# A change to a kernel

A Trainium2 kernel in raw Bass. Each change is traced through the code before it is run; then its result is given, and at the end why.

## The inputs

From the reference program:

~~~python
D_MODEL = 1024
BATCH = 1
SEQ = 256
DEPTH = 2
DEC_BATCH = 8
DEC_SEQ = 4
PAST_LEN = 1024
PAGE_SIZE = 128
HEAD_DIM = 64
ROT_DIM = HEAD_DIM // 4
ROPE_THETA = 500000.0
NORM_EPS = 1e-6
SCALE = HEAD_DIM ** -0.5
NEG_INF = -1e30
TINY = 1e-30
FORCE = 1e9
DIL_PATTERNS = ((128, 1), (512, 4), (2048, 16))
N_DIL = len(DIL_PATTERNS)
A_HEADS = 8
A_KV = 2
A_REP = A_HEADS // A_KV
A_WIDTH = A_HEADS * HEAD_DIM
A_QBLOCK = 128
B_WIDTH = D_MODEL // 2
CONV_W = 3
C_HEADS = 8
C_KV = 2
C_REP = C_HEADS // C_KV
C_WIDTH = C_HEADS * HEAD_DIM
CMP_LEN = 32
CMP_STRIDE = 16
CMP_HIDDEN = 2 * HEAD_DIM
SLC_BLOCK = 64
SLC_TOP = 16
WIN_C = 512
BAND = 128
C_QBLOCK = 64
N_NSA_ROWS = 4
N_BRANCH = 3
IN_NAMES = tuple(n for n, _ in IN_SPLITS)
IN_OFFSETS = tuple(int(v) for v in np.cumsum([w for _, w in IN_SPLITS])[:-1])
N_IN = sum(w for _, w in IN_SPLITS)
kernel_name = 'hybrid_dilated_conv_nsa_decoder_step'
~~~

The reference program's inputs, by name, type and shape:

~~~text
x_prompt: float32 [1, 256, 1024]
x_sample: float32 [8, 4, 1024]
cache_dil1_kv: float32 [2, 8, 128, 2, 2, 64]
cache_dil4_kv: float32 [2, 8, 512, 2, 2, 64]
cache_dil16_kv: float32 [2, 8, 1024, 2, 2, 64]
cache_win_kv: float32 [2, 8, 512, 2, 2, 64]
state_conv: float32 [2, 8, 2, 512]
cache_nsa_kv: float32 [2, 80, 128, 4, 2, 64]
page_table: int32 [8, 8]
norm_g: float32 [2, 1024]
w_in: float32 [2, 1024, 9752]
conv_w: float32 [2, 3, 512]
cmp_pe_k: float32 [2, 32, 64]
cmp_pe_v: float32 [2, 32, 64]
cmp_wk1: float32 [2, 2048, 128]
cmp_wk2: float32 [2, 128, 64]
cmp_wv1: float32 [2, 2048, 128]
cmp_wv2: float32 [2, 128, 64]
w_up_a: float32 [2, 512, 1024]
w_up_b: float32 [2, 512, 1024]
w_up_c: float32 [2, 512, 1024]
w_out: float32 [2, 1024, 1024]
final_norm_g: float32 [1024]
~~~

## The kernel

This version passes the check below. Parts that the changes do not touch are left out, as marked.

~~~python
import concourse.bass as bass
from concourse import mybir
import collections
import itertools
import numpy as np
FP32 = mybir.dt.float32
BF16 = mybir.dt.bfloat16
I32 = mybir.dt.int32
R32 = mybir.dt.float32r
ALU = mybir.AluOpType
ACT = mybir.ActivationFunctionType
AX = mybir.AxisListType
P = 128
D_MODEL = 1024
KT = D_MODEL // P
DEPTH = 2
SEQ = 256
REQ = 8
NEW = 4
NS = REQ * NEW
T = SEQ + NS
# ... lines 22 to 28 stand in the diff
HD = 64
HALF_ROT = 8
THETA = 500000.0
KV = 2
REP = 4
HEADS = KV * REP
# ... lines 35 to 43 left out
NCS = (PAST - CMP_LEN) // CMP_STRIDE + 1
NBLK = PAST // SLC
NPH = (REQ * PAGES * 5) // 4
D1, D4, D16, WIN = 128, 512, 1024, 512
K16 = D16 // 16 * NEW
HB = 2
RB = REQ // HB
PARTS = (P, P, NS)
TOK0 = (0, P, 2 * P)
G_TOK = 7
KEYED = ("d1", "d4", "d16", "win", "slc")
NK = len(KEYED)
VW = NK * P
VCOL = {n: P * i for i, n in enumerate(KEYED)}
A_TYPES = ("d1", "d4", "d16")
STEP = 4
CLASS = SEQ // STEP
# ... lines 61 to 63 left out
TILES = [("k", t) for t in KEYED] + [("cmp", 0), ("cmp", 1)] + [("q", t, r) for t in range(4) for r in range(REP)] + \
        [("v", t) for t in KEYED]
V_SLC = TILES.index(("v", "slc"))
V_FIRST, K_SLC = TILES.index(("v", "d1")), TILES.index(("k", "slc"))
# ... lines 68 to 82 left out
    at, out = 0, {}
# ... lines 84 to 88 left out
    layer = 0
def of_layer(key, layer):
    return (Now.layer if layer is None else layer, key)
class Signal:
    def __init__(self, nc, name, keys, by=1):
        self.sem, self.by, self.name = nc.alloc_semaphore(name), by, name
        self.place = {k: i + 1 for i, k in enumerate(keys)}
        assert len(self.place) == len(keys), name
        self.raised = 0
    def inc(self, key, layer=None):
        self.raised += 1
        assert self.place[of_layer(key, layer)] == self.raised, (self.name, key)
        return self.sem, self.by
    def at(self, key, layer=None):
        return self.sem, self.by * self.place[of_layer(key, layer)]
class Ring:
    def __init__(self, nc, name, keys, n, by=1, parts=lambda key: 1, free=True, first=0, given=(), restart=False,
# ... lines 106 to 108 left out
        self.full = [nc.alloc_semaphore(f"{name}{b}_full") for b in range(n)]
        self.free = [nc.alloc_semaphore(f"{name}{b}_free") for b in range(n)] if free else None
        self.released = set()
        self.slot, self.nth, self.fills, self.last = {}, {}, {}, {}
# ... lines 113 to 121 left out
    def buf(self, key, layer=None):
        return self.slot[of_layer(key, layer)]
    def fill(self, key, layer=None):
        return self.full[self.buf(key, layer)], self.by
    def is_full(self, key, layer=None):
        return self.full[self.buf(key, layer)], self.by * self.fills[of_layer(key, layer)]
    def release(self, key):
        k = of_layer(key, None)
        assert k not in self.released, k
        self.released.add(k)
        return self.free[self.slot[k]], 1
    def is_free(self, key):
        return self.free[self.buf(key)], self.nth[of_layer(key, None)] - 1
    def is_used(self, key, layer=None):
        return self.free[self.buf(key, layer)], self.nth[of_layer(key, layer)]
    def before(self, key):
        return self.last[of_layer(key, None)]
def wait(eng, sem_value):
    if sem_value[1] > 0:
        eng.wait_ge(*sem_value)
def by_class(z):
    lead = " ".join("pqr"[0:len(z.shape) - 1])
    return z.rearrange(f"{lead} (m c) -> {lead} c m", c=STEP)
# ... lines 145 to 159 left out
def steps(layer):
# ... lines 161 to 167 left out
    for i in range(len(TILES)):
# ... lines 169 to 171 left out
        if i == 0 and layer:
            out += [of_tile("split", 2), of_tile("round", 3), of_tile("split", 3), ("root",), ("rots",)]
        elif 0 < i < 4:
            out += tile_splits(*({2: (6,), 3: (7,)}, {1: (4, 5), 2: (6,), 3: (7,)})[layer].get(i, ()))
        elif i:
            if (layer, i) == (0, 4):
# ... lines 178 to 184 stand in the diff
                out.append((kind, NORM_AT[z]))
        if i in ROPE_AT:
            out.append(("rope",) + ROPE_AT[i])
        if i == TILES.index(("cmp", 1)):
            out.append(("pairs",))
    units, feats = prompt_units(), list(FEATS)
    out += [("vturn", 1), ("vturn", 2), ("gc",), ("score", units[0]), ("vturn", 3), ("vturn", 0)]
# ... lines 192 to 195 left out
    def ahead(kind):
        return [(kind, ("feat", n // 4), n % 4) for n in itertools.islice(coming[kind], 1)]
    pieces = [(hb, kind, bp, lh) for hb in range(HB) for kind in range(2) for bp in range(2) for lh in range(2)]
# ... lines 199 to 205 stand in the diff
        if i:
            out.append(("score", u))
        out += {14: [("pv", units[12])], 15: [("pv", units[13])]}.get(i, [])
# ... lines 209 to 211 left out
        out += [("exp", u)] + next_feat() + second("round") + late + [("scale", u)] + second("split") + [("gct",)] * (i == 0)
# ... lines 213 to 282 left out
    for layer in range(DEPTH):
# ... lines 284 to 291 left out
def trunk_program(nc, a, o):
    ALL = program_steps()
    STEPS = [s for layer, s in ALL if layer == 0]
    LAYERS = range(DEPTH)
# ... lines 296 to 312 left out
    ident = sb("ident", [P, P])
# ... lines 314 to 336 left out
    v_prompt = kvp[:, 0:2 * VW].rearrange("p (t n) -> p t n", t=2)
    v_new, v_stack = kvp[0:NS, 3968:3968 + VW], kvp[0:3 * NS, 3968:3968 + P]
# ... lines 339 to 346 left out
    g_hid, g_hidp, g_hidt = [old[:, 2820 + 64 * i:2820 + 64 * i + 2 * KV * NCP] for i in range(3)]
    w_gc = sb("w_gc", [P, KT, 32])
    gct = sb("gct", [P, 3, 24])
# ... lines 350 to 360 stand in the diff
    qTC = sb("qTC", [P, REP, SEQ])
    kT = sb("kT", [P, NK, SEQ])
    ktf = kT[:, :, :].rearrange("p t n -> p (t n)")
    kcr, kct = ktf[:, 0:256], ktf[:, 256:512]
    kTn = sb("kTn", [P, NK, NS])
# ... lines 366 to 381 left out
    rnB, total = short[:, KT * T:(KT + 1) * T], short[:, (KT + 1) * T:(KT + 1) * T + 3 * P]
# ... lines 383 to 401 left out
    ysb = old[:, 1874:1874 + n_ext]
    ustate = sb("ustate", [P, WT, 2 + REQ * 2])
# ... lines 404 to 409 stand in the diff
    w2 = sb("w2", [P, 2, HD])
    pe_c = sb("pe_c", [P, 2, 16])
    pe_b = sb("pe_b", [P, 2])
    kcz = sb("kcz", [P, KV, 32])
    PTc = [sb(f"PTc{hb}", [P, P]) for hb in range(HB)]
    small = sb("small", [P, 256])
    def col(at, n=1):
        return small[:, at:at + n]
    rn, eps = col(0, 3), col(3)
    rn_class, rn_tile = col(44, STEP), col(48, 2)
# ... lines 420 to 430 left out
    least, which, hitv, dropv = col(173), col(174), col(176, 16), col(192, 16)
    sgt = sb("sgt", [P, HB, 3, HEADS])
    ps = [nc.alloc_psum_tensor(f"bank{i}", [P, 512], FP32) for i in range(8)]
# ... lines 434 to 437 left out
    for layer, s in ALL:
# ... lines 439 to 441 left out
        elif k in ("proj", "gc", "feat", "gkc", "kc", "vc", "gate", "up", "down", "imp", "impsum") and not in_turn_bank(s):
# ... lines 443 to 463 left out
    PJ = Ring(nc, "proj_bank", pj_keys, 2)
    TR = Ring(nc, "turn_bank", tr_keys, 2)
# ... lines 466 to 468 left out
    pj = lambda k: ps[PJ.buf(k)]
    tr = lambda k: ps[2 + TR.buf(k)]
# ... lines 471 to 487 left out
    for hb in range(HB):
# ... lines 489 to 501 left out
    def bigb(k, big=big):
        if k in up_keys:
            return big[2][:, 2048 * UW.buf(k):2048 * (UW.buf(k) + 1)]
        return big[ring_of(k).buf(k)][:, :]
# ... lines 506 to 523 left out
    def split_part(z, k, q):
        n = z.shape[1] // 4
        return z[:, n * q:n * (q + 1)]
# ... lines 527 to 534 left out
    page_keys = sum([both("cmp", which, hb) for hb in range(HB) for which in range(2)], []) + both("slc", 0, 0) + \
        both("slc", 0, 1) + both("slc", 1, 0) + both("slc", 1, 1)
    PAGE_PLACES = [paged[0], paged[1], big[0]]
    PAGE_SLOTS = {("cmp", 0, 0): 1, ("cmp", 1, 0): 0, ("cmp", 0, 1): 1, ("cmp", 1, 1): 0, ("slc", 0, 0): 2,
# ... lines 539 to 546 stand in the diff
    def page_parts(piece):
        hb, kind, bp, lh = piece
        low = piece_rows(paged_r[PAGE_SLOTS[("cmp", kind, hb)]], piece)
        high = page_high[PIECES.index(piece) % 2].rearrange("p (m n) -> p m n", m=16)
        return [z.rearrange("p m (l n) -> p m l n", l=4) for z in (high, low)]
    def piece_rows(z, piece):
        _, _, bp, lh = piece
        rows = z[:, 2048 * bp:2048 * (bp + 1)].rearrange("p (m n) -> p m n", m=16)
# ... lines 555 to 561 left out
    sig = lambda name, keys, by=1: Signal(nc, name, layered(keys), by)
# ... lines 563 to 568 left out
    inverted = Signal(nc, "norm_factor_ready", all_of("root"))
# ... lines 570 to 605 left out
    dchain = nc.alloc_semaphore("dve_link")
    stored, stored_new = nc.alloc_semaphore("prompt_stored"), nc.alloc_semaphore("new_stored")
    copied = nc.alloc_semaphore("caches_copied")
    x_in = [nc.alloc_semaphore(f"x{i}_in") for i in range(KT // 2)]
    first_rounded, first_split = (Signal(nc, "first_rows_" + z, all_of("first")) for z in ("rounded", "split"))
    FIRST_ROWS = ((0, 1), (1, 2), (2, 3), (3, 4), (4, 6), (6, 8))
    first_in = [nc.alloc_semaphore(f"first_rows{i}_in") for i in range(len(FIRST_ROWS))]
# ... lines 613 to 622 stand in the diff
    tanhs = [s for s in STEPS if s[0] == "gate" or (s[0] == "feat" and s[1][0] == "z")]
    tanh_slot = {s: i % 4 for i, s in enumerate(tanhs)}
    def tanh_free(s):
# ... lines 626 to 628 left out
        before = tanhs[i - 4]
# ... lines 630 to 647 left out
        before = PTR.before(key)
        return pt_used(*before) if before else (None, 0)
    def big_used(layer, key):
        kind = key[0]
# ... lines 652 to 664 left out
        kind, which, hb, h = key
# ... lines 666 to 678 left out
    SMASKED = {"d4": [(0, 0, D4, "sd4", 0, "A", 0)], "mix": [(S_MIX, 0, MIX, "smix%d", 0, "A", 1)],
               "win": [(S_WIN, 0, WIN, "swin", 0, "win", 0)], "cmp": [(S_CMP, 0, NCS, "smisc%d", 2 * NS, "cmp", 0)],
               "new": [(S_WNEW, 0, NS, "smisc%d", 0, "win", 1), (S_SNEW, NS, NS, "smisc%d", NS, "slc", 2)]}
    def conv_window(y):
        return y[:, SEQ + 2:SEQ + 2 + 6 * REQ].rearrange("p (b t) -> p b t", t=6)
    CONSTS = [(rot_c[:, :], a["rot_c"]), (rot_s[:, :], a["rot_s"]), (ident[:, :], a["ident"])]
    LATE = [(page_no[:, :], a["page_table"]), (identb[:, :], a["identb"]), (masks[:, :], a["masks"]),
            (blk_c[:, :], a["blk_c"]), (blk_s[:, :], a["blk_s"]), (overlap[:, :], a["overlap"]), (group_sum[:, :], a["group_sum"]),
            (same_q[:, :], a["same_q"]), (pick[:, :, :], a["pick"]), (row_head[:, :], a["row_head"]),
# ... lines 688 to 696 stand in the diff
            queue.wait_ge(*big_used(Now.layer, split_keys[which - 2]))
        elif key[0:3] == ("slc", 0, 0):
            queue.wait_ge(*big_used(Now.layer, ("kA", 1)))
        elif key[0:3] == ("slc", 1, 0):
# ... lines 701 to 703 left out
        for i in page_share(key, z):
            b, g = divmod(i, PAGES)
            src = a["pool"][Now.layer, bass.ds(numbers[hb][i], 1), :, which + 2 * (kind == "slc"), :]
            queue.dma_start(request_pages(key, b)[:, g, :], src.rearrange("a p n -> (a p) n")).then_inc(*PG[z].fill(key))
    with nc.Block() as block:
        @block.sync
        def _(sp):
            Now.layer = 0
            def load_x(i):
                sp.dma_start(x[:, 2 * i:2 * i + 2, :], a["x"][:, 2 * i:2 * i + 2, :]).then_inc(x_in[i], 16)
            def load_first(i):
                cols = slice(512 * FIRST_ROWS[i][0], 512 * FIRST_ROWS[i][1])
                sp.dma_start(bigb(("tok", 0))[:, cols], a["w_first"][:, cols]).then_inc(first_in[i], 16)
# ... lines 717 to 730 left out
            for dst, src in CONSTS:
                sp.dma_start(dst, src).then_inc(const_in, 16)
            for layer in LAYERS:
# ... lines 734 to 739 stand in the diff
                    src = old[layer, b, NEW:n, :].rearrange("n c -> (n c)").rearrange("(s e) -> s e", s=16)
                    dst = new[layer, b, 0:n - NEW, :].rearrange("n c -> (n c)").rearrange("(s e) -> s e", s=16)
                    sp.dma_start(dst, src).then_inc(copied, 16)
                for key in loads:
                    if (layer, key) == (0, ("feat", 0)):
                        numbers = page_numbers(sp, 1)
                    at_key = {("vA", 0): both("cmp", 0, 0), ("kA", 1): both("cmp", 1, 0), ("vA", 1): both("cmp", 0, 1),
                              ("win", 1): both("cmp", 1, 1),
                              ("gate", 0, 0): both("slc", 0, 0) + both("slc", 0, 1) + [("slc", 1, 0, 0)],
                              ("up", 0, 0): [("slc", 1, 0, 1)] + both("slc", 1, 1)}
# ... lines 750 to 757 stand in the diff
                        sp.wait_ge(*pages_used(layer, ("slc", 1, 0, 1)))
                        sp.dma_start(x[:, :, :], a["x"] if layer == 0 else x_kept).then_inc(x_back, 16)
                    for user in place_used_by(layer, key):
                        sp.wait_ge(*big_used(*user))
# ... lines 762 to 772 left out
                    if kind == "tok":
                        dst, src = buf[:, :], a["w_tok"][layer, key[1]]
                    elif kind == "feat":
                        dst, src = buf[:, :], a["w_feat"][layer, key[1]]
                    elif kind == "kA":
                        dst, src = buf[:, 0:RB * 896], a["k_a"][layer, key[1]]
                    elif kind == "vA":
                        dst, src = buf[:, 0:RB * 896], a["v_a"][layer, key[1]]
                    elif kind == "win":
                        dst, src = buf[:, :], a["kv_win"][layer, key[1]]
                    elif kind == "gate":
                        dst, src = buf[:, :], a["w_gate"][layer, key[1], key[2]]
                    elif kind == "up":
                        dst, src = buf, a["w_up"][layer, key[1], key[2]]
# ... lines 787 to 793 stand in the diff
                        while layer_loads:
                            sp.dma_start(*layer_loads.pop(0)).then_inc(layer_in.sem, 16)
                    if key == ("feat", 5):
                        sp.wait_ge(*SC.is_full(("score", ("A", 1, REP - 1), KV - 1)))
                        sp.dma_start(long[:, :], a["w1"][layer]).then_inc(*w1_in.inc("all"))
# ... lines 799 to 804 left out
            for i in range(KT // 2):
                sp.wait_ge(y_ready, i + 1)
                sp.dma_start(o["y"][:, 2 * i:2 * i + 2, :], xnT[:, 2 * i:2 * i + 2, :]).then_inc(y_out, 16)
            sp.wait_ge(copied, 16 * DEPTH * len(copies))
            sp.wait_ge(y_out, 16 * (KT // 2))
        @block.gpsimd
        def _(pool):
            pool.wait_ge(*BIG.is_full(("tok", 2), 0))
            for dst, src in LATE:
                pool.dma_start(dst, src).then_inc(late_in, 16)
            numbers = page_numbers(pool, 0)
            def store(dst, src, done=stored_new):
                pool.dma_start(dst, src).then_inc(done, 16)
                return 1
            n_stores, n_new = 0, 0
            for layer, s in ALL:
                Now.layer = layer
                k = s[0]
                if (layer, s) == (1, ("root",)):
                    pool.wait_ge(*PJ.is_used(("down", 1, 3), 0))
                    pool.dma_start(x_kept, x[:, :, :]).then_inc(x_stored, 16)
                elif s == ("rope", "k", 0, 1):
# ... lines 827 to 832 stand in the diff
                elif s == ("vturn", 0):
# ... lines 834 to 840 stand in the diff
                    nk = P * (u[1] + 1)
                    pool.wait_ge(*weighed.at(u))
                    for z in range(2):
# ... lines 844 to 847 left out
                elif k == "pages":
                    if s[1] == 1:
                        pool.wait_ge(*u_state.at("all"))
# ... lines 851 to 855 left out
            pool.wait_ge(stored_new, 16 * n_new)
        @block.tensor
        def _(pe):
            mm = nc.tensor.matmul
# ... lines 860 to 871 left out
            def transposes(key, parts):
                wait(pe, TR.is_free(key))
                for i, (out, in_) in enumerate(parts):
                    n = in_.shape[0]
                    last = nc.tensor.transpose(out, in_, ident[0:n, 0:n])
                last.then_inc(*TR.fill(key))
# ... lines 878 to 880 left out
            for layer, s in ALL:
                Now.layer = layer
                k = s[0]
                if k == "root":
                    pe.wait_ge(set_up, 7)
                    wait(pe, TR.is_free(s))
                    if layer < DEPTH:
                        pe.wait_ge(*summed.at(("square", KT - 1)))
                        mm(tr(s)[:, 0:T], ones[:, :], total[:, 0:T], start=True, stop=True).then_inc(*TR.fill(s))
                        continue
                    pe.wait_ge(*summed.at(("square", KT - 2)))
                    for n, part in enumerate((total, squared_x[(KT - 1) % 2])):
                        if n:
                            pe.wait_ge(*squared.at(("square", KT - 1)))
                        for tt in range(3):
                            last = mm(tr(s)[:, tt:tt + 1], part[:, P * tt:P * (tt + 1)], ones[:, 0:1],
                                      start=(n == 0 and tt == 0), stop=(n == 1), skip_group_check=True)
                    last.then_inc(*TR.fill(s))
# ... lines 899 to 912 stand in the diff
                    for tt, n in enumerate(PARTS):
                        last = mm(tr(s)[:, P * tt:P * tt + n], rn[:, tt:tt + 1].to_broadcast([P, P]), ident[:, 0:n],
                                  start=True, stop=True, skip_group_check=True)
# ... lines 916 to 931 left out
                elif k == "proj":
# ... lines 933 to 935 left out
                    wait(pe, PJ.is_free(s))
# ... lines 937 to 940 left out
                elif k == "gc":
                    wait(pe, PJ.is_free(s))
                    pe.wait_ge(*gc_scaled.at("all"))
# ... lines 944 to 948 left out
                elif k == "gct":
# ... lines 950 to 952 left out
                    wait(pe, TR.is_free(s))
                    for tt in range(3):
                        last = mm(tr(s)[:, 32 * tt:32 * tt + 24], gcT_padded[:, P * tt:P * (tt + 1)],
                                  group_sum[:, :], start=True, stop=True, skip_group_check=True)
                    last.then_inc(*TR.fill(s))
                elif k == "vturn":
                    j = s[1]
# ... lines 960 to 975 stand in the diff
                    wait(pe, PJ.is_free(s))
                    if i == 0:
# ... lines 978 to 980 left out
                    precise(pj(s)[:, 0:T], lambda c: (wh[:, c, :], wl[:, c, :]),
                            lambda c: (xnT_high[:, c, :], xnT_low[:, c, :]), KT, item, q4).then_inc(*PJ.fill(s))
                elif k == "score":
# ... lines 984 to 988 left out
                    for g in range(KV):
                        wait(pe, SC.is_free(s + (g,)))
                    head_rows = [slice(HD * g, HD * (g + 1)) for g in range(KV)]
                    if br == "A":
                        for t in range(3):
                            for h in range(2):
                                mine = slice(P * qt + CLASS * h, P * qt + CLASS * (h + 1))
# ... lines 996 to 1017 left out
                elif k == "pvs":
# ... lines 1019 to 1021 left out
                    wait(pe, O.is_free(okey))
                    heads = ob(okey)[:, :].rearrange("p (r n) -> p r n", r=REP)
                    for i, (t, kb) in enumerate(unit_chunks(last_unit)):
                        for h in range(2 if t == "d4 and d16" else 1):
                            for g in range(KV):
                                rows = slice(HD * g, HD * (g + 1))
                                if t == "d4 and d16":
                                    mine = slice(CLASS * h, CLASS * (h + 1))
# ... lines 1030 to 1032 left out
                                else:
                                    vals = VCOL[t] + HD * g
                                    last = mm(heads[rows, :, :], v_prompt[:, kb, vals:vals + HD],
                                              four_heads[:, KV * i + g, :, :], start=(i == 0), stop=False,
                                              skip_group_check=True)
                    last.then_inc(*(O.fill(okey) if br == "A" else pv_done.inc(s)))
                elif k == "pv":
# ... lines 1040 to 1043 left out
                    if r == 0:
                        wait(pe, O.is_free(okey))
# ... lines 1046 to 1052 left out
                elif k == "ghid":
                    pe.wait_ge(*w1_in.at("all"))
                    pe.wait_ge(*paired.at("all"))
                    wait(pe, PJ.is_free(s))
# ... lines 1057 to 1076 left out
                elif k == "gates":
                    pe.wait_ge(*TR.is_used(("gct",)))
                    wait(pe, PJ.is_free(s))
                    for hb in range(HB):
                        last = mm(pj(s)[:, 32 * hb:32 * hb + 24], pick[:, hb, :], gct[:, 2, :], start=True, stop=True,
                                  skip_group_check=True)
                    last.then_inc(*PJ.fill(s))
                elif k == "cscore":
# ... lines 1085 to 1088 left out
                    mm(sc(s)[:, 0:256], identb[:, :], masks[:, m0:m1], start=True, stop=False,
                       skip_group_check=True)
# ... lines 1091 to 1146 left out
                elif k == "sscore":
                    _, hb, what = s
                    wait(pe, SC.is_free(s))
# ... lines 1150 to 1152 left out
                    elif what == "win":
                        pe.wait_ge(*BIG.is_full(("win", hb)))
# ... lines 1155 to 1179 left out
                    else:
                        z = int(what[-1])
                        for pg in PG:
                            for h in range(2):
                                pe.wait_ge(*pg.is_full(("slc", 0, hb, h)))
# ... lines 1185 to 1192 left out
                elif k == "imp":
                    hb = s[1]
                    pe.wait_ge(*TR.is_used(("cmpt", hb)))
                    wait(pe, PJ.is_free(s))
                    mm(pj(s)[:, 0:NBLK + 1], PTc[hb][:, :], overlap[:, :], start=True, stop=True)\
                        .then_inc(*PJ.fill(s))
                elif k == "impsum":
                    hb = s[1]
                    pe.wait_ge(*PJ.is_used(("imp", hb)))
                    wait(pe, ring_for(s).is_free(s))
                    mm(bank_for(s)[:, 0:NBLK + 1], same_q[:, :], impt, start=True, stop=True).then_inc(*ring_for(s).fill(s))
# ... lines 1204 to 1213 left out
                elif k == "spv":
                    _, hb, what = s
                    okey, pkey = ("o", "s", hb), ("sturn", hb, what)
                    if what == "d4":
                        wait(pe, O.is_free(okey))
                    pe.wait_ge(*pt_full(pkey))
                    pt, out = ptb(pkey), ob(okey)
                    if what in ("d4", "mix"):
                        pe.wait_ge(*BIG.is_full(("vA", hb)))
                        vals = bigb(("vA", hb))[:, 0:RB * 896].rearrange("p (b c n) -> p b c n", b=RB, c=7)
                        n, c0 = (4, 0) if what == "d4" else (3, 4)
                        for c in range(n):
                            for b in range(RB):
                                last = mm(out[32 * b:32 * (b + 1), 0:P], pt[:, P * c + 32 * b:P * c + 32 * (b + 1)],
# ... lines 1228 to 1234 stand in the diff
                        for c in range(4):
                            for b in range(RB):
                                last = mm(out[32 * b:32 * (b + 1), P:2 * P], pt[:, P * c + 32 * b:P * c + 32 * (b + 1)],
                                          vals[:, b, 4 + c, :], start=False, stop=False, skip_group_check=True)
                    elif what == "cnew":
                        pe.wait_ge(*PJ.is_used(("vc", hb)))
                        mm(out[:, P:2 * P], pt[:, 0:P], v_padded[:, 0:P], start=False, stop=True, skip_group_check=True)
                        mm(out[:, 2 * P:3 * P], pt[:, P:2 * P], v_padded[:, P:2 * P], start=False, stop=False,
                           skip_group_check=True)
                        for b in range(RB):
                            rows = slice(64 * (b % 2), 64 * (b % 2) + NCS)
                            last = mm(out[32 * b:32 * (b + 1), 3 * P:4 * P], PTc[hb][rows, 32 * b:32 * (b + 1)],
                                      vcs[hb][rows, P * (b // 2):P * (b // 2 + 1)], start=False, stop=True,
                                      skip_group_check=True)
                    else:
                        z = int(what[-1])
                        for pg in PG:
                            for h in range(2):
                                pe.wait_ge(*pg.is_full(("slc", 1, hb, h)))
# ... lines 1254 to 1264 left out
                elif k == "gate":
                    _, fh, i, q4 = s
                    wait(pe, PJ.is_free(s))
# ... lines 1268 to 1271 left out
                elif k == "up":
                    _, fh, i, q4 = s
                    pe.wait_ge(*o_split.at(i))
                    wait(pe, PJ.is_free(s))
# ... lines 1276 to 1279 left out
                elif k == "down":
                    _, nh, q4 = s
                    wait(pe, PJ.is_free(s))
# ... lines 1283 to 1287 left out
        def _(act):
# ... lines 1289 to 1291 left out
            for layer, s in ALL:
                Now.layer = layer
                k = s[0]
                if k == "start":
# ... lines 1296 to 1304 left out
                    f(xg_high[:, i, :] if layer < DEPTH else xg[:, i, :], x[:, i, :], ACT.Identity,
                      scale=gT[:, layer, i:i + 1]).then_inc(*x_rounded.inc(s))
# ... lines 1307 to 1313 left out
                elif k == "root":
                    act.wait_ge(*TR.is_full(s))
                    dst, src = (rnB, tr(s)[:, 0:T]) if layer < DEPTH else (rn, tr(s)[:, 0:3])
# ... lines 1317 to 1328 stand in the diff
                elif k == "proj" and TILES[s[1]][0] != "cmp":
                    i = s[1]
                    act.wait_ge(*proj_ring(layer, s).is_full(s))
                    kind = TILES[i][0]
# ... lines 1333 to 1344 stand in the diff
                elif k == "vturn":
                    act.wait_ge(*TR.is_full(s))
# ... lines 1347 to 1355 stand in the diff
                            factors = [rn_tile[:, j - 1:j], rn_class[:, 2 * j - 2:2 * j - 1], rn_class[:, 2 * j - 1:2 * j],
                                       rn[:, j - 1:j]]
                            for i, factor in enumerate(factors):
# ... lines 1359 to 1377 stand in the diff
                        act.wait_ge(*big_used(*high_used_by(layer, item)))
                    if item == ("gate", 0, 0):
# ... lines 1380 to 1383 left out
                    elif item == ("gate", 0, 2):
                        act.wait_ge(*pages_used(layer, ("slc", 1, 1, 1)))
                    elif item == ("up", 0, 0):
                        act.wait_ge(*(PJ.is_full(("gate", 0, 0, 1)) if q < 2 else pv_done.at(("spv", 1, "cnew"))))
                        if q == 2:
                            act.wait_ge(stored_new, 16 * NEW_STORES * (layer + 1))
# ... lines 1390 to 1393 left out
                elif k == "first":
                    c = s[1]
                    act.wait_ge(first_in[[first <= c < end for first, end in FIRST_ROWS].index(True)], 16)
                    f(first_high[:, c, :, :], first_raw[:, c, :, :], ACT.Copy).then_inc(*first_rounded.inc(s))
                elif k == "gc":
                    act.wait_ge(*PJ.is_full(s))
                    f(gcT, pj(s)[:, 0:T], ACT.Copy).then_inc(*PJ.release(s))
                elif k == "gct":
# ... lines 1402 to 1404 left out
                    last.then_inc(*TR.release(s))
                elif k == "feat":
                    kind, kt = s[1:]
                    if kind == "h":
# ... lines 1409 to 1411 left out
                        f(hsb[:, :], pj(s)[:, 0:T], ACT.Copy).then_inc(*PJ.release(s))
# ... lines 1413 to 1433 left out
                elif k == "pturn":
                    u = s[1]
                    wait(act, pt_place_free(u))
                    if u == UNITS[0] and layer:
                        act.wait_ge(x_stored, 16)
                    for j in turns_in(s[1]):
# ... lines 1440 to 1442 left out
                        f(pt_place(u, j), tr(key)[:, 0:cols].rearrange("p (b n) -> p b n", n=P), ACT.Copy)\
                            .then_inc(*TR.release(key))
                elif k == "ghid":
                    act.wait_ge(*PJ.is_full(s))
                    f(g_rows, pj(s)[:, 0:P], ACT.Copy).then_inc(*PJ.release(s))
                elif k == "ghidt":
                    act.wait_ge(*TR.is_used(s))
                    f(g_hidt, g_hidp, ACT.Tanh, scale=0.5).then_inc(*hid_tanh.inc(s))
                elif k == "wround":
                    kind, part = s[1:]
                    if kind == 0:
                        act.wait_ge(*PJ.is_full(("ghid",)))
# ... lines 1455 to 1479 left out
                elif k in ("gkc", "kc"):
# ... lines 1481 to 1483 left out
                    if k == "gkc":
                        act.wait_ge(*zeroed.at("all"))
                        blocks = vcz.rearrange("p (g j d) -> p g j d", g=KV, j=REP)
# ... lines 1487 to 1532 left out
        def _(dve):
# ... lines 1534 to 1564 left out
            for layer, s in ALL:
# ... lines 1566 to 1636 left out
                elif k == "rope":
# ... lines 1638 to 1646 left out
                    if kind == "k":
                        types = slice(4 * t + part.start, 4 * t + part.stop)
                        dilated = len([i for i in range(types.start, types.stop) if KEYED[i] in A_TYPES])
                        if dilated:
                            dst = kT[:, types.start:types.start + dilated, :].rearrange("p q (c m) -> p q c m", c=STEP)
# ... lines 1652 to 1657 left out
                    else:
# ... lines 1659 to 1663 left out
                        for kv in range(KV):
                            rows = slice(HD * kv, HD * (kv + 1))
# ... lines 1666 to 1759 left out
                elif k == "scale":
# ... lines 1761 to 1770 left out
                    else:
# ... lines 1772 to 1775 left out
                        gates = gct[:, qt, 8:24].rearrange("p (z g r) -> p z g r", z=2, g=KV)[:, :, :, r]
# ... lines 1777 to 2021 left out
    key = rb * 1000 + rg * 100 + rt
    c["same_q"] = (key[:, None] == key[None, :]).astype(f)
    pick = np.zeros((P, HB, P), f)
    for hb in range(HB):
# ... lines 2026 to 2051 left out
    for hb in range(HB):
        mine = jn // NEW == RB * hb + rb[:, None]
# ... lines 2054 to 2057 left out
    at, total = mask_at()
# ... lines 2059 to 2078 left out
    at, cols = 0, {}
# ... lines 2080 to 2182 left out
~~~

## The check

Each version is built for the chip and then run in the instruction-level simulator with its race detector on. The run must end, and the outputs must be finite and agree with the reference within bounds. A version can fail by a data race, a semaphore race, a deadlock, NaN or inf, wrong values, a read of memory that it has not written, or a refusal by the build. The simulator fills memory that was never written with NaN and refuses most reads of bytes that still belong to an earlier tile.

## Change 1, to the kernel above

~~~diff
--- before.py
+++ after.py
@@ -22,7 +22,7 @@
 PROMPT_STORES = 3
 POOL_PAGES = 15
 POOL_PAGES_FIRST = 8
-NEW_STORES = 3
+NEW_STORES = 6
 PAST = 1024
 PAGE = 128
 PAGES = PAST // PAGE
@@ -178,7 +178,7 @@
                 out += [("root",), ("rots",)]
             last_low = [("nlow", KT - 1)] if NORM_AT.get(i - 2) == KT - 1 else []
             out += last_low + tile_splits(*[n for n in (i + 4,) if n < len(TILES) + SPLIT_AHEAD])
-        if i == (2 if layer else 8):
+        if i == (14 if layer else 24):
             out.append(("rnt",))
         for kind, z in (("nround", i - 1), ("nlow", i - 2), ("norm", i)):
             if z in NORM_AT and (kind, NORM_AT[z]) not in out:
@@ -199,7 +199,7 @@
     begun = iter(pieces)
     begin = lambda: [(kind,) + z for z in itertools.islice(begun, 1) for kind in ("pround", "psplit")]
     w1_split = lambda kind, part: [("wround", kind, part), ("wsplit", kind, part)]
-    blocks = {(1, 1): [("gates",)], (4, 1): [("vstack",)], (10, 0): [("ghid",)],
+    blocks = {(1, 1): [("gates",)], (10, 0): [("ghid",)],
               (11, 0): [("ghidt",)], (12, 0): [("gkc",)], (13, 0): [("cscore", 0)], (14, 0): [("cturn", 0)],
               (14, 1): [("cpv", 0), ("gateC", 0)], (15, 0): [("cscore", 1)] + begin(), (15, 1): begin()}
     for i, u in enumerate(units):
@@ -350,11 +350,11 @@
     oT = [sb(f"oT_{m}", [P, WT, T]) for m in "abc"]
     raw_q = [oT[0], oT[2], oT[1], oT[0]]
     raw_v = oT[2]
-    v_near, v_win = raw_v[:, 0, :], raw_v[:, 3, :]
-    v_far = raw_v[:, 1:3, :].rearrange("p t n -> p (t n)")
-    far_blocks = v_far[:, 0:2 * SEQ].rearrange("p (c t m) -> p t c m", c=STEP, t=2)
-    def new_tokens(i):
-        return v_far[:, 2 * SEQ + NS * (i - 1):2 * SEQ + NS * i] if i in (1, 2) else raw_v[:, i, SEQ:T]
+    v_flat = raw_v[:, :, :].rearrange("p t n -> p (t n)")
+    v_near, v_far = v_flat[:, 0:SEQ], v_flat[:, SEQ:3 * SEQ]
+    v_fresh, v_win = v_flat[:, 3 * SEQ:3 * SEQ + 4 * NS], v_flat[:, 3 * SEQ + 4 * NS:4 * T]
+    near_blocks = v_near.rearrange("p (c m) -> p c m", c=STEP)
+    far_blocks = v_far.rearrange("p (c t m) -> p t c m", c=STEP, t=2)
     qTA = long[:, 0:3 * REP * SEQ].rearrange("p (t r n) -> p t r n", t=3, r=REP)
     w1 = long[:, :].rearrange("p (k l n) -> p k l n", k=2, l=16)
     mT = long[:, 0:KT * T].rearrange("p (k n) -> p k n", k=KT)
@@ -404,6 +404,7 @@
     ustart = sb("ustart", [P, WT, REQ, 2])
     conv_w = sb("conv_w", [P, WT, 3])
     tanh = sb("tanh", [P, 4, T])
+    rn_rows = tanh[0:1, :, :].rearrange("p i n -> p (i n)")[:, 0:5 * P]
     prod = sb("prod", [P, T])
     page_high = [qTC_high[:, :], rounded("tanh", [P, 4 * T], "_pages")[:, 0:1024]]
     raw_k = [oT[1][:, 0:4, :], prod[:, :].unsqueeze(1)]
@@ -539,8 +540,11 @@
                   ("slc", 0, 1): 1, ("slc", 1, 0): 3, ("slc", 1, 1): 0}
     HALF = RB * PAGES // 2
     def page_share(key, z):
+        mine = range(HALF * key[3], HALF * (key[3] + 1))
+        if key[0:3] == ("slc", 1, 1):
+            return [i for i in mine if (i % 4 != 3) == (z == 0)]
         n = POOL_PAGES_FIRST if key[0:3] == ("cmp", 0, 0) else POOL_PAGES
-        return [i for i in range(HALF * key[3], HALF * (key[3] + 1)) if (i % 2 == 0 and i < 2 * n) == (z == 0)]
+        return [i for i in mine if (i % 2 == 0 and i < 2 * n) == (z == 0)]
     PG = [Ring(nc, f"pages_{who}", layered(page_keys), 8, by=16, parts=lambda key, z=z: len(page_share(key, z)),
                free=False, slots=lambda key: 2 * PAGE_SLOTS[key[0:3]] + key[3])
           for z, who in enumerate(("pool", "sp"))]
@@ -613,10 +617,10 @@
     second_in = [nc.alloc_semaphore(f"second_weights{q}_in") for q in range(4)]
     by_row = lambda z: z.rearrange("p (c q n) -> p c q n", c=KT, q=4)
     first_raw, first_high, first_low = by_row(bigb(("tok", 0))), by_row(high(("tok", 0))), by_row(low(("tok", 0)))
+    by_row_ready = sig("norm_factor_by_row", ["all"])
     g_in, const_in, late_in = [nc.alloc_semaphore(n) for n in ("norm_g_in", "constants_in", "late_constants_in")]
-    v_stacked = Signal(nc, "new_values_stacked", [(z, "all") for z in LAYERS])
     FIRST = gate_keys[0]
-    first_half_in = [nc.alloc_semaphore(f"half_{i}_of_first_gate_in") for i in range(2)]
+    first_gate_in = [nc.alloc_semaphore(f"quarter_{i}_of_first_gate_in") for i in range(4)]
     x_kept = nc.dram_tensor("x_kept", [P, KT, T], FP32).ap()
     x_stored, x_back = nc.alloc_semaphore("x_stored"), nc.alloc_semaphore("x_back")
     set_up, ones_ready, y_ready, y_out = [nc.alloc_semaphore(n) for n in ("set_up", "ones_ready", "y_ready", "y_out")]
@@ -688,9 +692,9 @@
             (row_kv[:, :], a["row_kv"]), (row_some[:, :], a["row_some"]), (n_pads[:, :], a["n_pads"]), (number[:, :], a["number"])]
     def page_numbers(queue, z):
         queue.wait_ge(late_in, 16 * len(LATE))
+        mine = [sorted({i for key in page_keys if key[2] == hb for i in page_share(key, z)}) for hb in range(HB)]
         return [{i: queue.value_load(page_no[0:1, hb * RB * PAGES + i:hb * RB * PAGES + i + 1], min_val=0,
-                                     max_val=NPH - 1) for h in range(2) for i in page_share(("cmp", 1 - z, hb, h), z)}
-                for hb in range(HB)]
+                                     max_val=NPH - 1) for i in mine[hb]} for hb in range(HB)]
     def load_pages(queue, key, z, numbers):
         kind, which, hb, h = key
         if kind == "cmp" and hb == 0:
@@ -734,6 +738,9 @@
                 Now.layer = layer
                 n_copies, layer_loads = 0, []
                 copies = [(n, b) for n in ("dil1", "dil4", "dil16", "win") for b in range(REQ)]
+                def load_first_gate(q):
+                    sp.dma_start(split_part(bigb(FIRST), FIRST, q), split_part(a["w_gate"][layer, 0, 0], FIRST, q))\
+                        .then_inc(first_gate_in[q], 16)
                 def copy_cache(name, b):
                     old, new = a["cache_" + name], o["kept_" + name]
                     n = old.shape[2]
@@ -750,8 +757,8 @@
                     for page_key in at_key.get(key, []):
                         load_pages(sp, page_key, 1, numbers)
                         if page_key == ("slc", 1, 0, 1):
-                            sp.dma_start(bigb(FIRST)[:, 2048:4096], a["w_gate"][layer, 0, 0][:, 2048:4096])\
-                                .then_inc(first_half_in[1], 16)
+                            load_first_gate(2)
+                            load_first_gate(3)
                     if key == ("gate", 0, 0):
                         sp.wait_ge(*pages_used(layer, ("slc", 0, 0, 1)))
                     elif key == ("gate", 1, 0):
@@ -787,7 +794,8 @@
                     else:
                         dst, src = buf[:, :], a["w_out"][layer, key[1]]
                     if key == FIRST:
-                        sp.dma_start(dst[:, 0:2048], src[:, 0:2048]).then_inc(first_half_in[0], 16)
+                        load_first_gate(0)
+                        load_first_gate(1)
                     else:
                         sp.dma_start(dst, src).then_inc(*ring_of(key).fill(key))
                     if kind == "tok":
@@ -827,6 +835,14 @@
                     pool.wait_ge(*roped.at(("k", 0, 1)))
                     n_stores += store(o["keys_prompt"][layer], kT[:, :, :], stored)
                     n_new += store(o["keys_new"][layer], kTn[:, :, :])
+                elif k == "rnt":
+                    pool.wait_ge(*inverted.at(("root",)))
+                    fresh = rnB[0:1, SEQ:T].unsqueeze(1).to_broadcast([1, P // NS, NS])
+                    nc.gpsimd.tensor_copy(rn_rows[:, 0:P].rearrange("p (j t) -> p j t", t=NS), fresh)
+                    for c in range(STEP):
+                        one = by_class(rnB[0:1, 0:SEQ])[:, c, :].unsqueeze(1).to_broadcast([1, 2, CLASS])
+                        last = nc.gpsimd.tensor_copy(rn_rows[:, P * (c + 1):P * (c + 2)].rearrange("p (h m) -> p h m", h=2), one)
+                    last.then_inc(*by_row_ready.inc("all"))
                 elif k == "pairs":
                     pool.wait_ge(*PJ.is_used(("proj", TILES.index(("cmp", 1)))))
                     n_stores += store(o["raw_rows"][layer], raw_cmp, stored)
@@ -834,7 +850,9 @@
                     for j in (3, 0):
                         pool.wait_ge(*TR.is_used(("vturn", j)))
                     n_stores += store(o["values_prompt"][layer], v_prompt, stored)
-                    n_new += store(o["values_new"][layer], v_new)
+                    for i in range(len(A_TYPES)):
+                        n_new += store(o["values_new"][layer][:, P * i:P * (i + 1)], v_stack[NS * i:NS * (i + 1), :])
+                    n_new += store(o["values_new"][layer][:, VCOL["win"]:VW], v_new[:, VCOL["win"]:VW])
                 elif k == "scale" and s[1][0] == "C":
                     u = s[1]
                     slot = UNITS.index(u) % 2
@@ -899,14 +917,9 @@
                 elif k == "rnt":
                     pe.wait_ge(*inverted.at(("root",)))
                     pe.wait_ge(const_in, 16 * len(CONSTS))
-                    ordered = by_class(rnB[0:1, 0:SEQ])
-                    wait(pe, TR.is_free(s))
-                    for c in range(STEP):
-                        for h in range(2):
-                            mm(tr(s)[CLASS * h:CLASS * (h + 1), 3 + c:4 + c], ordered[:, c, :], ident[0:1, 0:1],
-                               start=True, stop=True, skip_group_check=True)
-                    transposes(s, [(tr(s)[0:PARTS[tt], tt:tt + 1], rnB[0:1, TOK0[tt]:TOK0[tt] + PARTS[tt]])
-                                   for tt in range(3)])
+                    pe.wait_ge(*by_row_ready.at("all"))
+                    rows = [rnB[0:1, 0:P], rnB[0:1, P:SEQ]] + [rn_rows[:, P * i:P * (i + 1)] for i in range(STEP + 1)]
+                    transposes(s, [(tr(s)[:, i:i + 1], z) for i, z in enumerate(rows)])
                 elif k == "spread":
                     pe.wait_ge(*inverted.at(("root",)))
                     wait(pe, TR.is_free(s))
@@ -960,16 +973,13 @@
                     for i in [V_SLC] if j == 0 else range(V_FIRST + 2, V_FIRST + 4):
                         pe.wait_ge(*PJ.is_used(("proj", i)))
                     if j == 0:
-                        transposes(s, [(tr(s)[0:PARTS[tt], P * tt:P * (tt + 1)],
-                                        prod[:, TOK0[tt]:TOK0[tt] + PARTS[tt]]) for tt in range(3)])
+                        transposes(s, [(tr(s)[:, P * tt:P * (tt + 1)], prod[:, t0:t0 + P])
+                                       for tt, t0 in enumerate((0, P, T - P))])
                     else:
-                        if j < 3:
-                            mine, c = slice(P * (j - 1), P * j), 2 * (j - 1)
-                            sources = [v_near[:, mine], v_far[:, P * c:P * (c + 1)], v_far[:, P * (c + 1):P * (c + 2)],
-                                       v_win[:, mine]]
-                        else:
-                            sources = [new_tokens(i) for i in range(4)]
-                        transposes(s, [(tr(s)[0:PARTS[j - 1], P * i:P * (i + 1)], z) for i, z in enumerate(sources)])
+                        mine, c = slice(P * (j - 1), P * j), 2 * (j - 1)
+                        sources = [v_fresh] if j == 3 else \
+                            [v_near[:, mine], v_far[:, P * c:P * (c + 1)], v_far[:, P * (c + 1):P * (c + 2)], v_win[:, mine]]
+                        transposes(s, [(tr(s)[:, P * i:P * (i + 1)], z) for i, z in enumerate(sources)])
                 elif k == "feat":
                     i = FEATS.index(s[1:])
                     item = ("feat", i // 4)
@@ -1228,7 +1238,7 @@
                                           vals[:, b, c0 + c, :], start=(what == "d4" and c == 0), stop=False,
                                           skip_group_check=True)
                     elif what == "anew":
-                        pe.wait_ge(*v_stacked.at("all"))
+                        pe.wait_ge(*TR.is_used(("vturn", 3)))
                         last = mm(out[:, 0:P], pt[0:3 * NS, 0:P], v_stack, start=False, stop=True, skip_group_check=True)
                     elif what == "win":
                         vals = bigb(("win", hb))[:, :].rearrange("p (b c n) -> p b c n", b=RB, c=8)
@@ -1317,12 +1327,12 @@
                     f(dst, src, ACT.Sqrt, bias=eps, scale=1.0 / D_MODEL).then_inc(*TR.release(s))
                 elif k == "rnt":
                     act.wait_ge(*TR.is_full(s))
-                    f(rn[:, 0:2], tr(s)[:, 0:2], ACT.Copy)
+                    f(rn, tr(s)[:, 0:3], ACT.Copy)
                     f(rn_class, tr(s)[:, 3:3 + STEP], ACT.Copy)
                     for h in range(2):
                         rows = slice(CLASS * h, CLASS * (h + 1))
-                        f(rn_tile[rows, :], tr(s)[rows, 3 + h:3 + STEP:2], ACT.Copy)
-                    f(rn[0:NS, 2:3], tr(s)[0:NS, 2:3], ACT.Copy).then_inc(*TR.release(s))
+                        last = f(rn_tile[rows, :], tr(s)[rows, 3 + h:3 + STEP:2], ACT.Copy)
+                    last.then_inc(*TR.release(s))
                 elif k == "nround":
                     act.wait_ge(*normed.at(("norm", s[1])))
                     f(xnT_high[:, s[1], :], xnT[:, s[1], :], ACT.Copy).then_inc(*norm_rounded.inc(s))
@@ -1333,12 +1343,14 @@
                     if TILES[i] in RAW_AFTER:
                         act.wait_ge(*roped.at(RAW_AFTER[TILES[i]]))
                     dst = raw_q[TILES[i][1]][:, TILES[i][2], :] if kind == "q" else raw_k[i // K_SLC][:, i % K_SLC, :] \
-                        if kind == "k" else prod[:, :] if i == V_SLC else raw_v[:, i - V_FIRST, :]
-                    if kind == "v" and TILES[i][1] in A_TYPES:
+                        if kind == "k" else prod[:, :]
+                    if kind == "v" and i != V_SLC:
                         t = i - V_FIRST
-                        classes = far_blocks[:, t - 1, :, :] if t else v_near[:, 0:SEQ].rearrange("p (c m) -> p c m", c=STEP)
-                        f(classes, by_class(pj(s)[:, 0:SEQ]), ACT.Copy)
-                        f(new_tokens(t), pj(s)[:, SEQ:T], ACT.Copy).then_inc(*PJ.release(s))
+                        if TILES[i][1] in A_TYPES:
+                            f(far_blocks[:, t - 1, :, :] if t else near_blocks, by_class(pj(s)[:, 0:SEQ]), ACT.Copy)
+                        else:
+                            f(v_win, pj(s)[:, 0:SEQ], ACT.Copy)
+                        f(v_fresh[:, NS * t:NS * (t + 1)], pj(s)[:, SEQ:T], ACT.Copy).then_inc(*PJ.release(s))
                         continue
                     f(dst, proj_bank(s)[:, 0:T], ACT.Copy, scale=SCALE if kind == "q" else 1.0)\
                         .then_inc(*proj_ring(layer, s).release(s))
@@ -1347,9 +1359,10 @@
                     j = s[1]
                     if j == 0:
                         slc = slice(VCOL["slc"], VCOL["slc"] + P)
-                        for tt, n in enumerate(PARTS):
-                            last = f(v_prompt[:, tt, slc] if tt < 2 else v_new[:, slc], tr(s)[0:n, P * tt:P * (tt + 1)],
-                                     ACT.Identity, scale=rn[0:n, tt:tt + 1])
+                        for tt in range(3):
+                            rows = slice(P - NS, P) if tt == 2 else slice(0, P)
+                            last = f(v_prompt[:, tt, slc] if tt < 2 else v_new[:, slc], tr(s)[rows, P * tt:P * (tt + 1)],
+                                     ACT.Identity, scale=rn[rows, tt:tt + 1])
                         last.then_inc(*TR.release(s))
                     else:
                         if j < 3:
@@ -1359,19 +1372,16 @@
                                 last = f(v_prompt[:, j - 1, P * i:P * (i + 1)], tr(s)[:, P * i:P * (i + 1)], ACT.Identity,
                                          scale=factor)
                         else:
-                            last = f(v_new[:, 0:512], tr(s)[0:NS, :], ACT.Identity, scale=rn[0:NS, 2:3])
+                            f(v_stack, tr(s)[0:3 * NS, 0:P], ACT.Identity, scale=rn[0:3 * NS, 2:3])
+                            last = f(v_new[:, VCOL["win"]:VCOL["win"] + P], tr(s)[3 * NS:P, 0:P], ACT.Identity,
+                                     scale=rn[3 * NS:P, 2:3])
                         last.then_inc(*TR.release(s))
-                elif k == "vstack":
-                    act.wait_ge(*TR.is_used(("vturn", 3)))
-                    for t in range(1, 3):
-                        last = f(v_stack[NS * t:NS * (t + 1), :], v_new[:, P * t:P * (t + 1)], ACT.Copy)
-                    last.then_inc(*v_stacked.inc("all"))
                 elif k == "round":
                     item, q = s[1:]
                     if (layer, item) == (0, ("tok", 1)):
                         act.wait_ge(second_in[q], 16)
                     elif item == FIRST:
-                        act.wait_ge(first_half_in[q // 2], 16 * (layer + 1))
+                        act.wait_ge(first_gate_in[q], 16 * (layer + 1))
                     else:
                         act.wait_ge(*ring_of(item).is_full(item))
                     if high_used_by(layer, item):
~~~

### Trace

1. The diff in order.
 - `NEW_STORES` goes 3 to 6.
 - `rnt` moves from tile 8/2 to 24/14 (layer 0/1).
 - The `vstack` block goes.
 - `raw_v` (`oT[2]`, 4 x 288 columns) is cut anew into near, far, fresh and win.
 - `rn_rows` is a view of `tanh`, partition 0, 640 columns.
 - `page_share` gives ("slc",1,1) a 3:1 split, and `page_numbers` follows.
 - `by_row_ready` comes and `v_stacked` goes.
 - The first gate weight has four semaphores instead of two.
 - Pool gains five copies at `rnt` and three more stores per layer.
 - PE `rnt` becomes seven transposes. `vturn` 0 and 3 use full 128-partition outputs.
 - PE `anew` waits on `vturn` 3.
 - ACT `rnt`, `proj` for v and `vturn` follow.

2. Pool copies. `fresh` is [1,32] broadcast to [1,4,32] and goes into `rn_rows[:, 0:128]` viewed as (4,32). For class c, `by_class(rnB[0:1, 0:SEQ])[:, c, :]` is [1,64], broadcast to [1,2,64], into columns 128(c+1) to 128(c+2). At c=0 this is 128:256, and at c=3 it is 512:640, the end of the view. `tanh` has 1152 columns, so it fits. All operands are SBUF on partition 0, which is legal for GpSimd.
 Does one increment on the last copy cover the other four? The Trainium skill's GPSIMD page warns that cores are not ordered against each other between Pool instructions. All five touch partition 0, which core 0 alone serves and takes in turn. That closes it.

3. Is `tanh` free when Pool writes it? In layer 0, the printed writers of `tanh` are the gate and `feat` z tanhs and the page pieces, and all come after the tile loop. In layer 1, Pool waits `inverted.at(("root",))`. That signal follows the squares of x, which need the `down` results, which need mT, made after the tanhs were read.
 Later writers: ACT passes `act.wait_ge(*TR.is_full(s))` at `rnt` before any tanh of the layer, and that fill follows PE's reads of `rn_rows`. Both directions close for ACT. Page pieces are likewise placed after that step.

4. PE `rnt`. Waits are `inverted`, `const_in` and `by_row_ready.at("all")`. The removed `wait(pe, TR.is_free(s))` still stands inside `transposes`. Each source is [1,128], n=1, and the output is a [128,1] column. The columns are 0 and 1 for prompt tokens, 2 for new tokens four times over, and 3+c for class c twice. The old code put class c in rows 0:64 and 64:128 of column 3+c, so the content is the same.
 ACT copies `tr(s)[:, 0:3]`, all written, to `rn`, which is three columns of `small` (eps is column 3). `rn_tile` still reads columns 3+h and 5+h. The release moves to the last copy, after every bank read. Closed.

5. Can the new Pool link deadlock? PE at `rnt` waits on Pool, and Pool walks the same `ALL` list. Its printed earlier steps wait on `roped` for k, on a projection used, and on `down` of the previous layer, all earlier in the list. The preamble waits on ("tok",2), loaded by SP. The waits of the `pages` steps (`big_used(Now.layer, split_keys[which - 2])`) and their places in the list are partly left out. Nothing printed forms a cycle.

6. Is `rnB` intact at tile 24, and is `rn` read earlier? Printed readers of `rn` are `vturn` and the final root/spread, and `vturn` follows the tile loop. `rnB` sits in `short`, whose other writers are left out. No printed line overwrites it within the tile loop.

7. Layout of v in `oT[2]`. Near is 0:256, far 256:768, fresh 768:896, win 896:1152, and 4T = 1152. They are disjoint and tile the buffer. Writes: tile 23 (d1) fills near and fresh 768:800. Tile 24 (d4) fills the far t=0 blocks and 800:832. Tile 25 fills t=1 and 832:864. Tile 26 (win) fills 896:1152 and 864:896. The `far_blocks` view is 4 classes x 2 x 64 = 512, correct.
 `raw_q[1]` is the same memory, and d1 now reaches head slot 2 (576:864). Does a rope still read it? q type 1 is tiles 11 to 14. The guard is `act.wait_ge(*roped.at(RAW_AFTER[TILES[i]]))`; the map's contents are left out. The d4 tile already wrote slots 1 and 2 right after d1, so only a guard keyed per v tile would matter, and none is visible.

8. `vturn` on PE. It waits for projections 25 and 26 used. ACT evacuates in order, so 23 and 24 are done too. For j=1, sources are near 0:128, far 0:128, far 128:256 and win 0:128. For j=2 they are near 128:256, far 256:512 in two, and win 128:256. For j=3, `v_fresh` [128,128] gives row 32t+n, token n of type t. For j=0, third source, `prod[:, 160:288]` puts new tokens in rows 96:128.

9. `vturn` on ACT. For j=3, `v_stack` rows 0:96 take bank rows 0:96 with `rn[0:96, 2:3]`, whose row 32t+n is token n's factor. The win part reads bank and scale rows 96:128 and writes partitions 0:32 of `v_new`. Is that shift legal? Input and scale start in the same partition, all starts are quadrant starts, and 32 rows are moved. The removed `vstack` moved rows 0:32 to 32 and 64 on ACT, the same kind of access. For j=0, rows 96:128 pair with the factors there. Values agree.

10. Does anyone still read `v_new` columns 128:384, no longer written? The old store did. The new ones read `v_stack[NS*i:NS*(i+1), :]` for i=0..2, and `v_new[:, 384:640]` for win and slc. Both are behind `TR.is_used` of `vturn` 3 and 0. `anew` reads `v_stack` behind `vturn` 3. `v_padded` is used for win and slc; its construction is left out.
 Store count: the old 3 was keys, values and one unprinted, so the new count is 1+4+1 = 6. ACT waits 16*6*(layer+1) = 96, then 192. It agrees.

11. Pages. HALF is 16. For ("slc",1,1,0) Pool takes 12 of 16 and SP the 4 with i%4==3; together they cover each page once, and `parts` uses the same function. Does every index have a register? `mine` is the union over all keys of that hb, so yes. Pool holds 15 + 24 = 39 values, up from 30. SP holds 24 + 17 = 41, as before. Pool's count is below what SP already carries.

12. First gate. Quarters are 4096/4 = 1024 columns. Quarters 0 and 1 load where half 0 did, and 2 and 3 where half 1 did. Each semaphore gets 16 per layer, and ACT waits `first_gate_in[q], 16 * (layer + 1)`. Each semaphore has one DMA in flight, so the skill's DMA warning on shared counts is met. Does rounding step q read only quarter q? `split_part` cuts by n*q, n being a quarter. The old halves fit the same reading.

13. Weighing. No fault follows from the printed lines. The riskiest new access is Pool's write of `rn_rows` over `tanh`. Before it, `inverted.at(("root",))` closes it, and after it `by_row_ready` with ACT's `TR.is_full(s)`. What is left is unprinted: the page waits on Pool ahead of `rnt`, `RAW_AFTER`, and the life of `rnB`. The forecast is that the version passes; a deadlock or race through those is the lesser chance.

Verdict before the run: it passes the check (chance of passing: 82 in 100).

### Result

The version passed the check.

## Why change 1 passed

A near version failed with a data race:

~~~text
RaceCondition: Single-core race (core 0)
READ(small_124) without proper synchronization with prior op WRITE(small_124) which is Activation instruction #94, but this READ is only synchronized with Activation instructions through #90.
Prior Instruction I-12586 : ACT Activation out=[dt.float32@small_124_set+48:[[256, 64], [1, 2]]] in=[dt.float32@bank3_set+3:[[512, 64], [2, 2]], 0, 1, 0] func=ActivationFunctionType.Copy 
Current Instruction I-12592 : ACT Activation wait:S[turn_bank0_full]>=2 out=[dt.float32@kvp_79_set:[[4608, 128], [1, 128]]] in=[dt.float32@bank2_set:[[512, 128], [1, 128]], 0, dt.float32@small_124_set+48:[[256, 128], [1, 1]], 0] func=ActivationFunctionType.Identity 
~~~

From that version to this one:

~~~diff
--- before.py
+++ after.py
@@ -179,5 +179,5 @@
             last_low = [("nlow", KT - 1)] if NORM_AT.get(i - 2) == KT - 1 else []
             out += last_low + tile_splits(*[n for n in (i + 4,) if n < len(TILES) + SPLIT_AHEAD])
-        if i == (14 if layer else 26):
+        if i == (14 if layer else 24):
             out.append(("rnt",))
         for kind, z in (("nround", i - 1), ("nlow", i - 2), ("norm", i)):
~~~

The weak point is a same-engine dependency. ACT `rnt` writes `rn_tile`, and ACT `vturn` 1 reads it as `scale`, behind its own `act.wait_ge(*TR.is_full(s))`. PE fills that bank after `pe.wait_ge(*PJ.is_used(("proj", i)))` for `range(V_FIRST + 2, V_FIRST + 4)`, tiles 25 and 26. So the read is ordered only behind ACT work up to tile 26's release.

With `if i == (14 if layer else 24)`, the `rnt` copies precede those releases on ACT, and the wait covers them. At 26, the copies fall outside what that wait covers. The message shows this: the write to `small_124` at +48 on 64 partitions, from `bank3` at +3 with step 2, is the `rn_tile` copy for h=0, the third of the four copies in ACT `rnt`. It is instruction #94, and synchronization reaches only #90. The ring gives no cover either, since `rnt` read `bank3` while `vturn` 1 used `bank2`.

The rule comes from the message: program order on ACT does not order a read after a write. The VectorE page agrees, with a ScalarE accumulator output read stale as the next `scale`. That the near version's plain copy goes stale on a chip is not run. The simulator pass settles nothing about the chip.

The trace in hindsight. The forecast was right. The recounts hold: 39 and 41 page registers, 6 stores with waits of 96 and 192, and `v_near`, `v_far`, `v_fresh`, `v_win` ending at 1152. The decisive check was missing: step 4 closed on bank contents and step 6 listed readers of `rn`, but neither asked what orders `rn_tile` before the `vturn` 1 read on the same engine. Step 8 quoted the deciding waits, for tiles 25 and 26, only for the v rows. Steps 5, 6 and 7 rested on left-out page waits, `short` writers and `RAW_AFTER`; the pass settles those doubts for the simulator. No second fault was named.

To carry over. When a step that writes a per-partition `scale` on ScalarE is moved in the order, find the semaphore wait that the later ScalarE reader inherits and check that the ScalarE increment behind it comes after the write.
